# A change to a kernel

A Trainium2 kernel in raw Bass for eight cores. Each change is traced through the code before it is run; then its result is given, and at the end why.

## The inputs

From the reference program:

~~~python
D_MODEL = 1024
BATCH = 8
SEQ = 2048
DEPTH = 2
DEC_BATCH = 128
DEC_SEQ = 1
PAST_LEN = 16384
PAGE_SIZE = 128
N_MIXERS = 2
N_POOL_LAYERS = (DEPTH + N_MIXERS - 1) // N_MIXERS
N_CONV_LAYERS = DEPTH // N_MIXERS
POOL_WINDOWS = (2, 4, 8, 16)
N_POOL_GROUPS = len(POOL_WINDOWS)
POOL_GROUP = D_MODEL // N_POOL_GROUPS
POOL_STATE = max(POOL_WINDOWS) - 1
CONV_WIDTH = 3
CONV_STATE = CONV_WIDTH - 1
D_CONV = D_MODEL
D_FF = 4 * D_MODEL
N_MEM = 256
MEM_HEADS = 4
MEM_HEAD_DIM = D_MODEL // MEM_HEADS
EPS = 1e-6
kernel_name = "hybrid_pool_shortconv_memxattn_step"
def setup_inputs(seed: int = 0) -> dict:
    key = jax.random.key(seed)
    ks = jax.random.split(key, 24)
    f32 = jnp.float32
    nrm = lambda k, shape, s: jax.random.normal(k, shape, f32) * s
    gain = lambda k, shape: 1.0 + 0.05 * jax.random.normal(k, shape, f32)
    mem_shape = (DEPTH, DEC_BATCH, N_MEM, MEM_HEADS, MEM_HEAD_DIM)
    return {
        "x_prompt": nrm(ks[0], (BATCH, SEQ, D_MODEL), 1.0),
        "x_sample": nrm(ks[1], (DEC_BATCH, DEC_SEQ, D_MODEL), 1.0),
        "state_pool": nrm(ks[2], (N_POOL_LAYERS, DEC_BATCH, POOL_STATE, D_MODEL), 1.0),
        "state_conv": nrm(ks[3], (N_CONV_LAYERS, DEC_BATCH, CONV_STATE, D_CONV), 1.0),
        "cache_mem_k": nrm(ks[4], mem_shape, 1.0),
        "cache_mem_v": nrm(ks[5], mem_shape, 1.0),
        "mem_prompt": nrm(ks[6], (BATCH, N_MEM, D_MODEL), 1.0),
        "g_mix": gain(ks[7], (DEPTH, D_MODEL)),
        "g_attn": gain(ks[8], (DEPTH, D_MODEL)),
        "g_mem": gain(ks[9], (DEPTH, D_MODEL)),
        "g_ffn": gain(ks[10], (DEPTH, D_MODEL)),
        "g_final": gain(ks[11], (D_MODEL,)),
        "w_pool": nrm(ks[12], (N_POOL_LAYERS, N_POOL_GROUPS, POOL_GROUP, POOL_GROUP), POOL_GROUP ** -0.5),
        "pool_scale": 0.5 + 0.1 * jax.random.normal(ks[13], (N_POOL_LAYERS, D_MODEL), f32),
        "w_conv_in": nrm(ks[14], (N_CONV_LAYERS, D_MODEL, 3 * D_CONV), D_MODEL ** -0.5),
        "w_conv": nrm(ks[15], (N_CONV_LAYERS, CONV_WIDTH, D_CONV), CONV_WIDTH ** -0.5),
        "w_conv_out": nrm(ks[16], (N_CONV_LAYERS, D_CONV, D_MODEL), D_CONV ** -0.5),
        "w_q": nrm(ks[17], (DEPTH, D_MODEL, D_MODEL), D_MODEL ** -0.5),
        "w_kv": nrm(ks[18], (DEPTH, D_MODEL, 2 * D_MODEL), D_MODEL ** -0.5),
        "w_o": nrm(ks[19], (DEPTH, D_MODEL, D_MODEL), D_MODEL ** -0.5),
        "w_up": nrm(ks[20], (DEPTH, D_MODEL, D_FF), D_MODEL ** -0.5),
        "w_down": nrm(ks[21], (DEPTH, D_FF, D_MODEL), D_FF ** -0.5),
    }
~~~

## The kernel

This version passes the check below. Parts that the changes do not touch are left out, as marked.

~~~python
import contextlib
from bisect import bisect_right
import numpy as np
import concourse.bass as bass
import concourse.mybir as mybir
from concourse.bass_utils import run_bass_kernel_spmd
F32 = mybir.dt.float32
BF16 = mybir.dt.bfloat16
AF = mybir.ActivationFunctionType
ALU = mybir.AluOpType
AX = mybir.AxisListType
PE, ACT, DVE, POOL, SP = "pe", "act", "dve", "pool", "sp"
NCORES = 8
D = 1024
NCH = 8
SEQ = 2048
NS = 16
NTOK = SEQ + NS
NMEM = 256
EPS = 1e-6
PSB = 1 << 24
MEM_BYTES = 212736
TILES = [(0, 416, 416, 0), (416, 416, 416, 0), (832, 416, 416, 0), (1248, 416, 416, 0), (1664, 400, 384, 16)]
NT = len(TILES)
TW = 416
R_MIX, R_ATTN, R_MEM, R_FFN, R_FINAL, R_PSCALE, R_WCONV = 0, 2, 4, 6, 8, 9, 10
NGV = 13
NBC = 4 * 160 + 4 * 48
TAIL = 128
POOL_WINDOWS = (2, 4, 8, 16)
N_ATT_S = (7, 8)
NQC = 4
class V:
    __slots__ = ("ap", "ivs", "excl")
    def __init__(self, ap, ivs, excl=False):
        self.ap, self.ivs, self.excl = ap, ivs, excl
class Op:
    __slots__ = ("eng", "kind", "fn", "chan", "idx", "sig", "val", "cwaits", "dwaits")
class Seg:
    __slots__ = ("w", "rc", "rd")
    def __init__(self):
        self.w, self.rc, self.rd = None, {}, []
    def copy(self):
        s = Seg()
        s.w, s.rc, s.rd = self.w, dict(self.rc), list(self.rd)
        return s
class Tracker:
    def __init__(self):
        self.bounds = [0, 1 << 40]
        self.segs = [Seg()]
    def _split(self, x):
        i = bisect_right(self.bounds, x) - 1
        if self.bounds[i] == x:
            return i
        self.bounds.insert(i + 1, x)
        self.segs.insert(i + 1, self.segs[i].copy())
        return i + 1
# ... lines 58 to 72 left out
class Prog:
    def __init__(self):
        self.q = {e: [] for e in (PE, ACT, DVE, POOL, SP)}
        self.tr = Tracker()
        self.chan_count = {}
        self.last = {}
    def add(self, eng, kind, fn, reads, writes, chan=None, after=()):
        op = Op()
        op.eng, op.kind, op.fn, op.chan = eng, kind, fn, chan
# ... lines 82 to 84 left out
        for v in reads:
            for lo, hi in v.ivs:
                self.tr.access(lo, hi, op, v.excl, deps)
        for v in writes:
            for lo, hi in v.ivs:
                self.tr.access(lo, hi, op, True, deps)
        deps.update(after)
        deps.discard(op)
        cw, dw = {}, {}
# ... lines 94 to 110 left out
def _prod(xs):
    r = 1
    for x in xs:
        r *= x
    return r
def build_program():
    nc = bass.Bass("TRN2", target_bir_lowering=False)
    P = Prog()
    def din(name, shape):
        return nc.dram_tensor(name, list(shape), F32, kind="ExternalInput").ap()
    def dout(name, shape):
        return nc.dram_tensor(name, list(shape), F32, kind="ExternalOutput").ap()
# ... lines 123 to 149 left out
    q_d = nc.dram_tensor("qrows", [2, NQC, NS, D], BF16, kind="Internal").ap()
    memn_d = nc.dram_tensor("memn1", [128, NCH * NMEM], BF16, kind="Internal").ap()
    es = contextlib.ExitStack()
    MEM = es.enter_context(nc.sbuf_tensor("MEM", [128, MEM_BYTES // 2], BF16))
    PS = es.enter_context(nc.psum_tensor("PS", [128, 8, 512], F32))
    def DV(ap):
        return V(ap, [])
    class T:
        def __init__(self, off, dt, shape):
            assert off % 4 == 0
            self.off, self.dt, self.shape = off, dt, tuple(shape)
            self.esz = 4 if dt == F32 else 2
            n = _prod(shape)
# ... lines 163 to 173 left out
            for d in reversed(shape):
                st.append(s)
                s *= d
            self.strides = tuple(reversed(st))
        def __call__(self, *idx, p=None):
            idx = list(idx) + [slice(None)] * (len(self.shape) - len(idx))
            rng = []
            for i, d in zip(idx, self.shape):
                if isinstance(i, int):
                    rng.append((i, i + 1))
                else:
# ... lines 185 to 187 left out
                    rng.append((a, b))
            key = (slice(None) if p is None else slice(p[0], p[1]),) + tuple(idx)
            ap = self.ap[key]
            k = len(self.shape)
            while k > 1 and rng[k - 1] == (0, self.shape[k - 1]):
                k -= 1
            ivs = []
            def rec(dim, base):
                if dim == k - 1:
                    a, b = rng[dim]
                    lo = base + a * self.strides[dim]
                    hi = base + b * self.strides[dim]
                    ivs.append((self.off + lo * self.esz, self.off + hi * self.esz))
                    return
                for i in range(rng[dim][0], rng[dim][1]):
                    rec(dim + 1, base + i * self.strides[dim])
            rec(0, 0)
            return V(ap, ivs)
    def sl(a, b):
        return slice(a, b)
    def PSv(bank, a, b, m=128):
        return V(PS[0:m, bank, a:b], [(PSB + bank * 2048, PSB + (bank + 1) * 2048)], excl=True)
    def PSr(bank, pat, m=128, **kw):
        return V(PS[0:m, bank, :].rearrange(pat, **kw), [(PSB + bank * 2048, PSB + (bank + 1) * 2048)], excl=True)
    def PSr2(bank):
        return V(PS[:, bank, 0:NCH * NS].rearrange("p (c b) -> p c b", c=NCH), PSv(bank, 0, 1).ivs, True)
    bank_ctr = [0]
    bank_mod = [7]
    def nxt():
        b = bank_ctr[0] % bank_mod[0]
        bank_ctr[0] += 1
        return b
    top = [0]
    def palloc(dt, shape):
        t = T(top[0], dt, shape)
        top[0] += (t.nbytes + 63) // 64 * 64
        return t
    X = palloc(F32, [NCH, NTOK])
# ... lines 226 to 228 left out
    SLOT = [palloc(BF16, [NCH, D]) for _ in range(3)]
    IDF = palloc(F32, [128])
    IDB = palloc(BF16, [128])
    ONESB = palloc(BF16, [128])
    G = palloc(F32, [NCH, 16])
    HALO = palloc(F32, [NCH, 2])
    SS = palloc(F32, [4, 8])
    PBZ = [palloc(BF16, [8, NS]) for _ in range(2)]
    QS = palloc(BF16, [D])
    OB = T(QS.off, BF16, [256])
    RDS = palloc(F32, [1])
    OTS = palloc(BF16, [NCH, NS])
    PALL = T(OTS.off, BF16, [8, NS])
    SCR0 = top[0]
    SLOT += [palloc(BF16, [NCH, D]) for _ in range(2)]
    SCRB = top[0]
    SCR_BYTES = MEM_BYTES - SCR0
    class Scratch:
        def __init__(self, at=SCR0):
            self.top = at
        def alloc(self, dt, shape):
            t = T(self.top, dt, shape)
            self.top += (t.nbytes + 63) // 64 * 64
            assert self.top <= MEM_BYTES, ("scratch overflow", self.top - SCR0, SCR_BYTES)
            return t
    def mm(out, lhsT, rhs, start, stop):
        P.add(PE, "c", lambda e, o=out.ap, l=lhsT.ap, r=rhs.ap: e.matmul(out=o, lhsT=l, rhs=r, start=start, stop=stop),
              [lhsT, rhs], [out])
    def mmx(out, lhsT, rhs, start, stop, is_transpose=False):
        P.add(PE, "c", lambda e, o=out.ap, l=lhsT.ap, r=rhs.ap: e.matmul(out=o, lhsT=l, rhs=r, start=start, stop=stop,
                                                                   is_transpose=is_transpose, skip_group_check=True),
              [lhsT, rhs], [out])
    def tp(out, in_, ident):
        P.add(PE, "c", lambda e, o=out.ap, i=in_.ap, d=ident.ap: e.transpose(out=o, in_=i, identity=d), [in_, ident], [out])
    def dot(out, in0, in1, acc):
        P.add(DVE, "c", lambda e, o=out.ap, a=in0.ap, b=in1.ap, c=acc.ap: e.scalar_tensor_tensor(
            out=o, in0=a, scalar=1.0, in1=b, op0=ALU.mult, op1=ALU.mult, accum_out=c), [in0, in1], [acc])
    def sumsq(out, in_, acc):
        P.add(ACT, "c", lambda e, o=out.ap, i=in_.ap, a=acc.ap: e.activation(out=o, in_=i, func=AF.Square, accum_out=a), [in_], [out, acc])
    def recip(out, in_):
        P.add(DVE, "c", lambda e, o=out.ap, i=in_.ap: e.reciprocal(out=o, in_=i), [in_], [out])
    def act(out, in_, func, scale=1.0, bias=0.0):
        rd = [in_]
        sc = scale
        if isinstance(scale, V):
            rd.append(scale)
            sc = scale.ap
        P.add(ACT, "c", lambda e, o=out.ap, i=in_.ap: e.activation(out=o, in_=i, func=func, bias=bias, scale=sc), rd, [out])
    def stt(out, in0, scalar, in1, op0, op1, eng=DVE):
        rd = [in0, in1]
        sc = scalar
        if isinstance(scalar, V):
            rd.append(scalar)
            sc = scalar.ap
        P.add(eng, "c", lambda e, o=out.ap, a=in0.ap, b=in1.ap: e.scalar_tensor_tensor(out=o, in0=a, scalar=sc, in1=b, op0=op0, op1=op1),
              rd, [out])
    def tt(out, in0, in1, op, eng=DVE):
        P.add(eng, "c", lambda e, o=out.ap, a=in0.ap, b=in1.ap: e.tensor_tensor(out=o, in0=a, in1=b, op=op), [in0, in1], [out])
    def tsc(out, in0, s1, op0, eng=DVE):
        rd = [in0]
        sc = s1
        if isinstance(s1, V):
            rd.append(s1)
            sc = s1.ap
        P.add(eng, "c", lambda e, o=out.ap, a=in0.ap: e.tensor_scalar(out=o, in0=a, scalar1=sc, scalar2=None, op0=op0), rd, [out])
    def cp(out, in_, eng=DVE):
        if eng == ACT:
            P.add(ACT, "c", lambda e, o=out.ap, i=in_.ap: e.copy(out=o, in_=i), [in_], [out])
        else:
            P.add(eng, "c", lambda e, o=out.ap, i=in_.ap: e.tensor_copy(out=o, in_=i), [in_], [out])
    def red(out, in_, eng=DVE):
        P.add(eng, "c", lambda e, o=out.ap, i=in_.ap: e.tensor_reduce(out=o, in_=i, axis=AX.X, op=ALU.add), [in_], [out])
    def memset(out, val, eng=DVE):
        P.add(eng, "c", lambda e, o=out.ap: e.memset(o, val), [], [out])
    def dma(q, out, in_, chan, after=()):
        return P.add(q, "d", lambda e, o=out.ap, i=in_.ap: e.dma_start(out=o, in_=i), [in_], [out], chan=chan, after=after)
    evac_ctr = [0]
    def evac_eng():
        evac_ctr[0] += 1
        return ACT if evac_ctr[0] % 2 else DVE
    def wsrc_sq(ap2d):
        return ap2d.rearrange("(kc p) e -> p kc e", p=128)
# ... lines 311 to 325 left out
    def claim(name, at=None):
        i = slot_free.pop(0) if at is None else at
        if at is not None:
            slot_free.remove(at)
        slot_of[name] = i
        return SLOT[i]
    def free(*names):
        for name in names:
            slot_free.append(slot_of.pop(name))
    USLOT = [T(U3OFF + i * NCH * D * 2, BF16, [NCH, D]) for i in range(2)]
    def load_u(name, i):
        dma(POOL, USLOT[i](), DV(wsrc_sq(wsrc[name])), f"wu{i}")
        return USLOT[i]
    def load(name, at=None):
        t = claim(name, at)
        dma(POOL, t(), DV(wsrc_sq(wsrc[name])), f"w{slot_of[name]}")
    pieces = []
    def load_slowly(name):
        pieces.extend((name, kc) for kc in range(NCH))
    def trickle():
        if pieces:
            name, kc = pieces.pop(0)
            if kc == 0:
                claim(name)
            dma(POOL, W(name)(kc), DV(wsrc_sq(wsrc[name])[:, kc, :]), f"w{slot_of[name]}")
    def W(name):
        return SLOT[slot_of[name]]
    dma(SP, IDF(), DV(ident_d), "ci")
    memset(ONESB(), 1.0)
    memset(HALO(), 0.0)
    BUF = [T(SCRB + i * NCH * TW * 2, BF16, [NCH, TW]) for i in range(4)]
    def norm_a(ti, U, n=None, parts=1):
        c0 = TILES[ti][0]
        n = n or TILES[ti][1]
        w = NCH // parts
        for a in range(0, NCH, w):
            act(U(sl(a, a + w), sl(0, n)), X(sl(a, a + w), sl(c0, c0 + n)), AF.Square)
    def norm_b(ti, grow, U, RSTD, n=None):
        norm_r(ti, U, RSTD, n)
        norm_s(ti, grow, U, RSTD, n)
    def norm_p(ti, U, RSTD, n=None):
        n = n or TILES[ti][1]
        bk = nxt()
        for i in range(2):
            for h in range(4):
                mmx(V(PS[32 * h:32 * h + 32, bk, 0:n], PSv(bk, 0, 1).ivs, True), ONESB(sl(0, 32)), U(4 * i + h, sl(0, n)), i == 0, i == 1)
        hi, lo = [T(RSTD.off + i * n * 2, BF16, [n]) for i in range(2)]
        cp(hi(), PSv(bk, 0, n), eng=ACT)
        tt(lo(), PSv(bk, 0, n), hi(), ALU.subtract)
    def norm_r(ti, U, RSTD, n=None):
        n = n or TILES[ti][1]
        bk = nxt()
        for i in range(2):
            mm(PSv(bk, 0, n), ONESB(), T(RSTD.off + i * n * 2, BF16, [n])(), i == 0, i == 1)
        act(PSv(bk, 0, n), PSv(bk, 0, n), AF.Ln, scale=1.0 / (32 * D), bias=EPS)
        act(RSTD(sl(0, n)), PSv(bk, 0, n), AF.Exp, scale=-0.5)
    def norm_s(ti, grow, U, RSTD, n=None, cs=range(NCH)):
        c0 = TILES[ti][0]
        n = n or TILES[ti][1]
        for c in cs:
            stt(U(c, sl(0, n)), X(c, sl(c0, c0 + n)), G(c, sl(grow, grow + 1)), RSTD(sl(0, n)), ALU.mult, ALU.mult)
# ... lines 387 to 389 left out
    def project(Wt, memn, dst, st, od, k, chan):
        bk = nxt()
        for j in range(2):
            c = 2 * k + j
            for kc in range(NCH):
                mm(PSv(bk, j * NMEM, (j + 1) * NMEM), Wt(kc, sl(c * 128, (c + 1) * 128)), memn(kc), kc == 0, kc == NCH - 1)
        cp(st(), PSv(bk, 0, 2 * NMEM), eng=ACT)
        cp(dst, V(st.ap.rearrange("p (j n) -> p j n", j=2), st().ivs), eng=DVE)
        dma(SP, DV(od[2 * k * 128:(2 * k + 2) * 128, :].rearrange("(j p) n -> p j n", p=128)),
            V(st.ap.rearrange("p (j n) -> p j n", j=2), st().ivs), chan)
    def prelude():
        bank_mod[0] = 8
        su = Scratch(U3OFF)
        MEMN = su.alloc(BF16, [NCH, NMEM])
        SQJ = su.alloc(BF16, [D])
        TR = su.alloc(BF16, [NCH, NMEM])
        ST = [su.alloc(F32, [512]) for _ in range(3)]
        PLB = [su.alloc(BF16, [NCH, 128]) for _ in range(2)]
        WQT = [su.alloc(BF16, [NCH, 128]) for _ in range(2)]
        UTM = [su.alloc(BF16, [D]) for _ in range(2)]
# ... lines 410 to 412 left out
        XSR, UCB = b1.alloc(F32, [D]), b1.alloc(BF16, [D])
        UF = T(BUF[2].off, F32, [D])
        SCB = T(BUF[3].off, F32, [4, 256])
        STB = [b3.alloc(BF16, [D]) for _ in range(2)]
        UTM += [b3.alloc(BF16, [D]), T(BUF[2].off + UF.nbytes, BF16, [D])]
        PLS = b3.alloc(BF16, [NCH, NS])
        assert b3.top <= BUF[3].off + BUF[3].nbytes and b1.top <= BUF[1].off + BUF[1].nbytes
        STAT = T(SCRB + 4 * NCH * TW * 2, F32, [3, 20])
        SK, SQ_, SV, SO, SQK = [claim(nm) for nm in ("wk0", "wq0", "wv0", "wo0", "wqk0")]
        sv = Scratch(SV.off)
        XB = [sv.alloc(F32, [D]) for _ in range(4)]
        XB = XB[0:2] + [T(BUF[i].off, F32, [D]) for i in range(3)] + XB[2:4]
        NXB = len(XB)
        so = Scratch(SO.off)
        BANDS = so.alloc(BF16, [NBC])
        WP = so.alloc(BF16, [2, 4, 256])
        WPS = so.alloc(BF16, [2, 4, 256])
        GBC = so.alloc(F32, [D])
        MEMN1 = T(GBC.off, BF16, [NCH, NMEM])
        sk = Scratch(SQK.off)
        MR = [sk.alloc(F32, [D]) for _ in range(2)]
        WPF = [sk.alloc(F32, [4, 256]) for _ in range(2)]
        def st_(row, i, p=None):
            return STAT(row, sl(i, i + 1), p=p)
        def xrow(tb):
            return XB[tb % NXB]()
        def xload(tb):
            dma(SP, xrow(tb), DV(x_d[tb * 128:(tb + 1) * 128, :]), f"x{tb % NXB}")
        def rstd(i, p=None):
            act(st_(1, i, p), st_(0, i, p), AF.Ln, scale=1.0 / D, bias=EPS)
            act(st_(2, i, p), st_(1, i, p), AF.Exp, scale=-0.5)
        memset(STAT(), 1.0)
        act(st_(0, 19), st_(0, 18), AF.Exp)
        xload(0)
        dma(SP, GV2(p=(0, NGV)), DV(gv_d), "c")
        xload(1)
        dma(POOL, BANDS(), DV(bands_d), "wp")
        for cc in range(2):
            dma(POOL, WPF[cc](), DV(wpool_d[cc].rearrange("p (g e) -> p g e", g=4)), "wpf")
        dma(POOL, SCB(), DV(gv_d[R_PSCALE:R_PSCALE + 1, :].broadcast_to([128, D])), "wpf")
        xload(2)
        xload(3)
        for nb in range(2):
            dma(SP, MR[nb](), DV(mem_d[nb * 128:(nb + 1) * 128, :]), "mr")
        for tb in range(4, NXB):
            xload(tb)
        cp(IDB(), IDF())
        def gains():
            bk = nxt()
            for c in range(NCH):
                tp(PSv(bk, c * 16, c * 16 + NGV), GV2(sl(c * 128, (c + 1) * 128), p=(0, NGV)), V(IDF.ap[0:NGV, 0:NGV], IDF().ivs))
            cp(G(sl(0, NCH), sl(0, NGV)), V(PS[:, bk, 0:128].rearrange("p (c r) -> p c r", c=NCH)[:, :, 0:NGV], PSv(bk, 0, 1).ivs, True))
        def poolw():
            for cc in range(2):
                for g in range(4):
                    stt(WP(cc, g), WPF[cc](g), G(2 * g + cc, sl(R_MIX, R_MIX + 1)), SCB(g), ALU.mult, ALU.mult)
        def weights():
            dma(POOL, SK(), DV(wsrc_sq(wsrc["wk0"])), f"w{slot_of['wk0']}", after=(P.last[ACT],))
        def poolws():
            for cc in range(2):
                tt(WPS(cc), WPF[cc](), SCB(), ALU.mult, eng=POOL)
            dma(POOL, SQ_(), DV(wsrc_sq(wsrc["wq0"])), f"w{slot_of['wq0']}")
            for i in range(2):
                dma(POOL, STB[i](p=(0, 120)), DV(spool_d[i * 120:(i + 1) * 120, :]), "stb")
        def stA(tb):
            u = UTM[tb % 4]
            sumsq(u(), xrow(tb), st_(0, tb))
            rstd(tb)
            tsc(u(), xrow(tb), st_(2, tb), ALU.mult)
        def last_rows():
            tb = 15
            pr = (96, 128)
            stt(UF(p=pr), XB[tb % NXB](p=pr), st_(2, tb, pr), GBC(p=pr), ALU.mult, ALU.mult)
            dma(SP, DV(npp_d), UF(p=(113, 128)), "uf")
        def stB(tb):
            bks = [nxt(), nxt()]
# ... lines 489 to 502 left out
        def stC(tb):
# ... lines 504 to 519 left out
            if tb == 11:
                dma(SP, GBC(), DV(gv_d[R_MIX:R_MIX + 1, :].broadcast_to([128, D])), "gbc")
                dma(SP, XSR(p=(0, NS)), DV(xs_d), "xsr")
            if tb == 15:
                last_rows()
                dma(POOL, SV(), DV(wsrc_sq(wsrc["wv0"])), f"w{slot_of['wv0']}")
        def mem_stats():
            for nb in range(2):
                sumsq(SQJ(), MR[nb](), st_(0, 16 + nb))
                rstd(16 + nb)
                tsc(MR[nb](), MR[nb](), st_(2, 16 + nb), ALU.mult)
        def mem_turn(half):
# ... lines 532 to 544 left out
            if half == 1:
                spill.append(dma(SP, DV(memn_d), V(MEMN1.ap.rearrange("p c n -> p (c n)"), MEMN1().ivs), "spill"))
        st_ctr = [0]
        def kv(name, od, k):
            i = st_ctr[0] % 3
            st_ctr[0] += 1
            project(W(name), MEMN, TR(sl(2 * k, 2 * k + 2)), ST[i], od[0], k, f"rst{i}")
        def wq_turn(dc):
            wt = WQT[dc % 2]
            for half in range(2):
                bk = nxt()
                for j in range(4):
                    c = half * 4 + j
                    mm(PSv(bk, j * 128, (j + 1) * 128), W("wq0")(dc, sl(c * 128, (c + 1) * 128)), IDB(), True, True)
                cp(wt(sl(half * 4, half * 4 + 4)), PSr(bk, "p (j t) -> p j t", j=4), eng=evac_eng())
        def foldk(dc):
            wt = WQT[dc % 2]
            for hp in range(2):
                bk = nxt()
                for hh in range(2):
                    for j in range(2):
                        c = 4 * hp + 2 * hh + j
                        mm(PSv(bk, hh * 256, (hh + 1) * 256), wt(c), TR(c), j == 0, j == 1)
                cp(SQK(dc, sl(hp * 512, (hp + 1) * 512)), PSv(bk, 0, 512), eng=evac_eng())
        def foldv(h, nb):
            for half in range(2):
                bk = nxt()
                for j in range(2):
                    c = 2 * h + j
                    mm(PSv(bk, 0, 512), TR(c, sl(nb * 128, (nb + 1) * 128)), W("wo0")(c, sl(half * 512, (half + 1) * 512)), j == 0, j == 1)
                cp(W("vwo0")(2 * h + nb, sl(half * 512, (half + 1) * 512)), PSv(bk, 0, 512), eng=evac_eng())
        P16 = (0, NS)
        def samples_a():
            bk = nxt()
            for c in range(NCH):
                tp(PSv(bk, c * 16, c * 16 + 16), XSR(sl(c * 128, (c + 1) * 128), p=P16), V(IDF.ap[0:NS, 0:NS], IDF().ivs))
            cp(X(sl(0, NCH), sl(SEQ, NTOK)), V(PS[:, bk, 0:128].rearrange("p (c r) -> p c r", c=NCH), PSv(bk, 0, 1).ivs, True))
            sumsq(UCB(p=P16), XSR(p=P16), st_(0, 18, P16))
            rstd(18, P16)
            stt(XSR(p=P16), XSR(p=P16), st_(2, 18, P16), GBC(p=P16), ALU.mult, ALU.mult)
            cp(UCB(p=P16), XSR(p=P16))
            dma(SP, DV(nps_d[:, 14, :]), XSR(p=P16), "ucf")
        def samples_b():
            bk = nxt()
            for c in range(NCH):
                wi = c // 2
                sb = 640 + wi * 48
                out = PSv(bk, c * 16, c * 16 + 16)
                mm(out, STB[0](sl(c * 128, (c + 1) * 128), p=(0, 120)), BANDS(sl(sb, sb + 16), p=(0, 120)), True, False)
                mm(out, STB[1](sl(c * 128, (c + 1) * 128), p=(0, 120)), BANDS(sl(sb + 16, sb + 32), p=(0, 120)), False, False)
                mm(out, UCB(sl(c * 128, (c + 1) * 128), p=P16), BANDS(sl(sb + 32, sb + 48), p=P16), False, True)
            cp(PLS(), V(PS[:, bk, 0:128].rearrange("p (c b) -> p c b", c=NCH), PSv(bk, 0, 1).ivs, True), eng=ACT)
        def samples_c():
            bk = nxt()
            for g in range(4):
                for j in range(2):
                    ec = 2 * g + j
                    for cc in range(2):
                        mm(PSv(bk, ec * 16, ec * 16 + 16), WPS(cc, g, sl(j * 128, (j + 1) * 128)), PLS(2 * g + cc), cc == 0, cc == 1)
            xv = X(sl(0, NCH), sl(SEQ, NTOK))
            tt(xv, V(PS[:, bk, 0:128].rearrange("p (c b) -> p c b", c=NCH), PSv(bk, 0, 1).ivs, True), xv, ALU.add)
            dma(POOL, SO(), DV(wsrc_sq(wsrc["wo0"])), f"w{slot_of['wo0']}")
        extra = {s: [] for s in range(20)}
# ... lines 608 to 613 left out
        for k in range(4):
            extra[13 + k].append(lambda k=k: kv("wk0", mk_d, k))
        extra[11].append(lambda: norm_a(0, BUF[0], parts=2))
        extra[12].append(lambda: norm_p(0, BUF[0], RSTDE))
# ... lines 618 to 633 left out
        for dc in range(NCH):
# ... lines 635 to 641 left out
            if dc == 5:
                samples_c()
        late.extend(lambda k=k: kv("wv0", mv_d, k) for k in range(4))
        late.extend(lambda h=h, nb=nb: foldv(h, nb) for h in range(4) for nb in range(2))
    RSTDE = T(U3OFF + U3_BYTES - TW * 4, F32, [TW])
    RSTDQ = T(QS.off, F32, [TW])
    SEQS = [[0, 4, 1, 2, 3]] * 2
    def first_norm(l, RSTD):
        norm_b(SEQS[l][0], R_ATTN + l, BUF[0], RSTD)
    def kv1_fill():
        TRK = T(BUF[1].off, BF16, [NCH, NMEM])
        TRV = [T(BUF[1].off + TRK.nbytes, BF16, [4, NMEM]), T(QS.off, BF16, [4, NMEM])]
# ... lines 654 to 656 left out
        def begin():
            load("wk1")
            s = Scratch(claim("kvx").off)
            mem["n"] = s.alloc(BF16, [NCH, NMEM])
            mem["st"] = [s.alloc(F32, [512]) for _ in range(2)]
            n = mem["n"]
            dma(SP, V(n.ap.rearrange("p c n -> p (c n)"), n().ivs), DV(memn_d), "memn", after=tuple(spill))
        def kv(name, od, dst, k):
            project(W(name), mem["n"], dst[k // 2](sl(k % 2 * 2, k % 2 * 2 + 2)), mem["st"][k % 2], od[1], k, f"kst{k % 2}")
        def foldk(dc):
            for hp in range(2):
                bk = nxt()
                for hh in range(2):
                    for j in range(2):
                        c = 4 * hp + 2 * hh + j
                        mm(PSv(bk, hh * 256, (hh + 1) * 256), W("wqT1")(c, sl(dc * 128, (dc + 1) * 128)), TRK(c), j == 0, j == 1)
                cp(W("wqk1")(dc, sl(hp * 512, (hp + 1) * 512)), PSv(bk, 0, 512), eng=evac_eng())
        def foldv(h, nb):
            for half in range(2):
                bk = nxt()
                for j in range(2):
                    c = 2 * h + j
                    mm(PSv(bk, 0, 512), TRV[c // 4](c % 4, sl(nb * 128, (nb + 1) * 128)),
                       W("wo1")(c, sl(half * 512, (half + 1) * 512)), j == 0, j == 1)
                cp(W("vwo1")(2 * h + nb, sl(half * 512, (half + 1) * 512)), PSv(bk, 0, 512), eng=evac_eng())
        def swap(old, new):
            free(old)
            load(new)
        def need_slot(fn):
            fn.need = True
            return fn
        trk = [T(TRK.off + hf * 4 * NMEM * 2, BF16, [4, NMEM]) for hf in range(2)]
        items.append(begin)
        items += [None] * 7
        items += [lambda k=k: kv("wk1", mk_d, trk, k) for k in range(4)]
        items.append(lambda: swap("wk1", "wv1"))
        items += [None] * 6
        items += [lambda k=k: kv("wv1", mv_d, TRV, k) for k in range(4)]
        items.append(lambda: swap("wv1", "wqT1"))
        items += [None] * 3
        def mid_k():
            free("kvx")
            claim("wqk1")
        items.append(mid_k)
        items += [None] * 4
        items += [lambda dc=dc: foldk(dc) for dc in range(NCH)]
        items.append(lambda: swap("wqT1", "wo1"))
        items.append(need_slot(lambda: claim("vwo1")))
        items += [None] * 4
        items += [lambda h=h, nb=nb: foldv(h, nb) for h in range(4) for nb in range(2)]
        items.append(lambda: swap("wo1", "cin_b"))
        return items
    conv = {}
    CUT = [BUF[1], BUF[0]]
    def conv_nA(ti):
        norm_a(ti, CUT[ti % 2], parts=2)
    def conv_nP(ti):
        norm_p(ti, CUT[ti % 2], RSTDQ)
    def conv_nB(ti):
        norm_b(ti, R_MIX + 1, CUT[ti % 2], RSTDQ)
    def conv_begin():
        bank_mod[0] = 8
        s2 = Scratch(claim("convx").off)
        conv["gate"] = [s2.alloc(BF16, [NCH, TW]), BUF[2]]
        conv["ch"] = [s2.alloc(F32, [2 + TW]) for _ in range(2)]
        conv["sct"] = s2.alloc(F32, [NCH, NS, 2])
        conv["nc"] = s2.alloc(F32, [NCH, 2 + NS])
        conv["stg"] = s2.alloc(F32, [D])
        assert s2.top <= W("convx").off + W("convx").nbytes
        g = Scratch(BUF[3].off)
        conv["gc"] = [g.alloc(F32, [TW]) for _ in range(2)]
        conv["acc"] = [g.alloc(F32, [TW]) for _ in range(2)]
    def conv_state():
        STG, SCT = conv["stg"], conv["sct"]
        dma(SP, STG(p=(0, 32)), DV(sconv_d), "stg0")
        dma(SP, DV(ncs_d[:, 0, :]), DV(sconv_d.rearrange("(b j) d -> b j d", j=2)[:, 1, :]), "d2d")
    def conv_state2():
        STG, SCT = conv["stg"], conv["sct"]
        bk = nxt()
        for c in range(NCH):
            tp(PSv(bk, c * 32, (c + 1) * 32), STG(sl(c * 128, (c + 1) * 128), p=(0, 32)), V(IDF.ap[0:32, 0:32], IDF().ivs))
        cp(SCT(), V(PS[:, bk, 0:256].rearrange("p (c b j) -> p c b j", c=NCH, b=NS), PSv(bk, 0, 1).ivs, True))
    def conv_in(ti, mid):
        c0, n, npmt, ns = TILES[ti]
        last = ti == NT - 1
        ut, gate = CUT[ti % 2], conv["gate"][ti % 2]
        CH, GC, ACC, SCT = conv["ch"], conv["gc"], conv["acc"], conv["sct"]
        Wb, Wc, Wh = W("cin_b"), conv["cin_c"], conv["cin_h"]
        for c in range(NCH):
            k = c % 2
            bb, bc_, bh = nxt(), nxt(), nxt()
            for bkx, Wt in ((bc_, Wc), (bh, Wh), (bb, Wb)):
                for kc in range(NCH):
                    mm(PSv(bkx, 0, n), Wt(kc, sl(c * 128, (c + 1) * 128)), ut(kc, sl(0, n)), kc == 0, kc == NCH - 1)
            cp(GC[k](sl(0, n)), PSv(bc_, 0, n), eng=ACT)
            cp(CH[k](sl(0, 2)), HALO(c))
            tt(CH[k](sl(2, 2 + n)), PSv(bh, 0, n), GC[k](sl(0, n)), ALU.mult)
            act(ACC[k](sl(0, n)), CH[k](sl(2, 2 + n)), AF.Copy, scale=G(c, sl(R_WCONV + 2, R_WCONV + 3)))
            stt(ACC[k](sl(0, npmt)), CH[k](sl(1, 1 + npmt)), G(c, sl(R_WCONV + 1, R_WCONV + 2)), ACC[k](sl(0, npmt)),
                ALU.mult, ALU.add)
            stt(ACC[k](sl(0, npmt)), CH[k](sl(0, npmt)), G(c, sl(R_WCONV + 0, R_WCONV + 1)), ACC[k](sl(0, npmt)),
                ALU.mult, ALU.add)
            if last:
                for j in range(2):
                    stt(ACC[k](sl(npmt, n)), SCT(c, sl(0, NS), 1 - j), G(c, sl(R_WCONV + 1 - j, R_WCONV + 2 - j)),
                        ACC[k](sl(npmt, n)), ALU.mult, ALU.add)
                cp(conv["nc"](c), CH[k](sl(npmt, npmt + 2 + NS)))
            else:
                cp(HALO(c), CH[k](sl(npmt, npmt + 2)))
            tt(gate(c, sl(0, n)), PSv(bb, 0, n), ACC[k](sl(0, n)), ALU.mult)
            mid(c)
    def conv_out(ti):
        c0, n, npmt, ns = TILES[ti]
        Wco, gate = W("cout"), conv["gate"][ti % 2]
        for ec in range(NCH):
            bk = nxt()
            for kc in range(NCH):
                mm(PSv(bk, 0, n), Wco(kc, sl(ec * 128, (ec + 1) * 128)), gate(kc, sl(0, n)), kc == 0, kc == NCH - 1)
            tt(X(ec, sl(c0, c0 + n)), PSv(bk, 0, n), X(ec, sl(c0, c0 + n)), ALU.add)
    def conv_phase():
        conv_begin()
        for ti in range(NT):
            def mid(c, ti=ti):
                if c == 0 and ti:
                    conv_out(ti - 1)
                if ti == 0 and c == 2:
                    conv_state()
                if ti == 1 and c == 1:
                    conv_state2()
                if c == 1 and ti == NT - 1:
                    norm_a(SEQS[1][0], BUF[0], parts=2)
                if c == 2 and 0 < ti < NT - 1:
                    conv_nA(ti + 1)
                if c == (0 if ti == 0 else 2 if ti == NT - 1 else 3):
                    if ti == NT - 1:
                        norm_p(SEQS[1][0], BUF[0], RSTDQ)
                    else:
                        conv_nP(ti + 1)
                if c == (2 if ti == 0 else 3 if ti == NT - 1 else 5):
                    first_norm(1, RSTDQ) if ti == NT - 1 else conv_nB(ti + 1)
            conv_in(ti, mid)
        free("cin_b")
        load("wq1")
    def conv_tail():
        conv_out(NT - 1)
        free("cout")
        load_slowly("up1_0")
    def conv_tail2():
        STG, NCV = conv["stg"], conv["nc"]
        bks = [nxt(), nxt()]
        for c in range(NCH):
            tp(PSv(bks[c // 4], (c % 4) * 128, (c % 4 + 1) * 128, m=2 + NS), NCV(c), IDF())
        for hf in range(2):
            cp(STG(sl(hf * 512, (hf + 1) * 512), p=(0, 2 + NS)), PSv(bks[hf], 0, 512, m=2 + NS), eng=evac_eng())
        dma(SP, DV(ncp_d), STG(p=(0, 2)), "stg0")
        dma(SP, DV(ncs_d[:, 1, :]), STG(p=(2, 2 + NS)), "stg0")
        free("convx")
        load_slowly("dn1_0")
    def attn_phase(l, fill=()):
        bank_ctr[0] = bank_ctr[0] % 8 % 7
        bank_mod[0] = 7
        su = Scratch(U3OFF)
        KSU = [su.alloc(F32, [D]) for _ in range(4)]
        VSU = [su.alloc(BF16, [2, D]) for _ in range(2)]
        RD = [su.alloc(F32, [TW]) for _ in range(2)]
        RSTD = T(RSTDE.off, F32, [TW])
        assert su.top <= RSTD.off
        WQK, VWO = W(f"wqk{l}"), W(f"vwo{l}")
        KSA = [T(WQK.off + i * 4096, F32, [D]) for i in range(4)]
        qst = []
        QBU = [T(QS.off, BF16, [D]), T(U3OFF + 4 * 4096 + 2 * 4160 + 2 * TW * 4, BF16, [D])]
        assert QBU[1].off + QBU[1].nbytes <= RSTDE.off and su.top <= QBU[1].off
        QBA = [QBU[0], T(VWO.off + 2 * 4160, BF16, [D])]
        VSA = [T(VWO.off + i * 4160, BF16, [2, D]) for i in range(2)]
        WOS = T(WQK.off, BF16, [NCH, D])
        s2 = Scratch(SCRB)
        BT = [s2.alloc(BF16, [NCH, TW]) for _ in range(2)]
        PT = [s2.alloc(BF16, [NCH, TW]) for _ in range(2)]
        RSTDM = T(BT[0].off, F32, [TW])
        R = [T(BT[0].off + (i + 1) * TW * 4, F32, [TW]) for i in range(3)]
        H = [PT[1], PT[0]]
        HS = s2.alloc(BF16, [NCH, NS])
        seq = SEQS[l]
        n_last = TILES[NT - 1][1]
        n_att = N_ATT_S[l]
        OBK = 7
        def stage(b):
            return (KSU, VSU, "u") if b < n_att else (KSA, VSA, "a")
        def N2a(k):
            norm_a(seq[k], BT[k % 2])
        def N2p(k):
            norm_p(seq[k], BT[k % 2], RSTD)
        def N2b(k):
            norm_b(seq[k], R_ATTN + l, BT[k % 2], RSTD)
        def QSAMP():
            Wq = W(f"wq{l}")
            npmt = TILES[NT - 1][2]
            for hf in range(2):
                bk = nxt()
                for kc in range(NCH):
                    mm(PSv(bk, 0, 512, m=NS), BT[1](kc, sl(npmt, npmt + NS)), Wq(kc, sl(hf * 512, (hf + 1) * 512)), kc == 0, kc == NCH - 1)
                cp(QS(sl(hf * 512, (hf + 1) * 512), p=(0, NS)), PSv(bk, 0, 512, m=NS), eng=ACT)
            for r in range(NQC):
                qst.append(dma(SP, DV(q_d[l, r]), QS(p=(0, NS)), "qst"))
            SDQ(0)
            free(f"wq{l}")
            load_slowly(f"up{l}_1" if l else "up0_0")
        def S(k, mid):
            n = TILES[seq[k]][2]
            ut, pt = BT[k % 2], PT[k % 2]
            def den(h):
                bd = nxt()
                for x in range(2):
                    mm(PSv(bd, 0, n), ONESB(), pt(2 * h + x, sl(0, n)), x == 0, x == 1)
                act(PSv(bd, 0, n), PSv(bd, 0, n), AF.Ln)
                act(RD[h % 2](sl(0, n)), PSv(bd, 0, n), AF.Exp, scale=-1.0)
                for x in range(2):
                    tt(pt(2 * h + x, sl(0, n)), pt(2 * h + x, sl(0, n)), RD[h % 2](sl(0, n)), ALU.mult)
            for m in range(NCH):
                bk = nxt()
                for kc in range(NCH):
                    mm(PSv(bk, 0, n), WQK(kc, sl(m * 128, (m + 1) * 128)), ut(kc, sl(0, n)), kc == 0, kc == NCH - 1)
                act(pt(m, sl(0, n)), PSv(bk, 0, n), AF.Exp, scale=1.0 / 16.0)
                if m % 2 == 1 and m > 1:
                    den(m // 2 - 1)
                mid(m)
            return lambda: den(3)
        def O(k, mid):
            c0, _, n, _ = TILES[seq[k]]
            pt = PT[k % 2]
            for ec in range(NCH):
                bk = nxt()
                for m in range(NCH):
                    mm(PSv(bk, 0, n), VWO(m, sl(ec * 128, (ec + 1) * 128)), pt(m, sl(0, n)), m == 0, m == NCH - 1)
                tt(X(ec, sl(c0, c0 + n)), PSv(bk, 0, n), X(ec, sl(c0, c0 + n)), ALU.add)
                mid(ec)
        def SDK(b):
            KS, _, nm = stage(b)
            for x in range(2):
                i = (2 * b + x) % 4
                dma(SP, KS[i](), DV(ck_d[l, b, x * 128:(x + 1) * 128, :]), f"k{nm}{i}")
        def SDQ(b):
            w = 128 // NQC
            for r in range(NQC):
                dma(SP, (QBU if b < n_att else QBA)[b % 2](p=(r * w, (r + 1) * w)), DV(q_d[l, r, b:b + 1, :].broadcast_to([w, D])), f"qb{b % 2}", after=tuple(qst))
        def SDV(b):
            _, VS, nm = stage(b)
            v = VS[b % 2]
            for x in range(2):
                dma(POOL, v(x), DV(cv_d[l, b, x * 128:(x + 1) * 128, :]), f"v{nm}{b % 2}")
        def SA(b):
            KS, _, _ = stage(b)
            qb = (QBU if b < n_att else QBA)[b % 2]
            for x in range(2):
                for h in range(4):
                    kv = KS[(2 * b + x) % 4](sl(h * 256, (h + 1) * 256))
                    dot(kv, kv, qb(sl(h * 256, (h + 1) * 256)), SS(b % 4, sl(x * 4 + h, x * 4 + h + 1)))
            memset(PBZ[b % 2](), 0.0, eng=POOL)
        def SE(b):
            act(PBZ[b % 2](sl(0, 8), b), SS(b % 4), AF.Exp, scale=1.0 / 16.0)
            act(PALL(sl(0, 8), b), SS(b % 4), AF.Exp, scale=1.0 / 16.0)
        def SB(b):
            _, VS, _ = stage(b)
            for x in range(2):
                for h in range(4):
                    mmx(V(PS[32 * h:32 * h + NS, OBK, 0:256], PSv(OBK, 0, 1).ivs, True), PBZ[b % 2](x * 4 + h),
                        VS[b % 2](x, sl(h * 256, (h + 1) * 256)), b == 0 and x == 0, b == NS - 1 and x == 1)
        def sample(b):
            last = n_att - 1 if b < n_att else NS - 1
            if b not in (0, n_att):
                SB(b - 1)
            if b < last:
                SDK(b + 1)
                SDV(b + 1)
                SDQ(b + 1)
            SA(b)
        def fin_a():
            bk = nxt()
            for x in range(2):
                for h in range(4):
                    mmx(V(PS[32 * h:32 * h + NS, bk, 0:1], PSv(bk, 0, 1).ivs, True), PALL(x * 4 + h), ONESB(sl(0, 1)), x == 0, x == 1)
            for h in range(4):
                p = (32 * h, 32 * h + NS)
                pv = lambda a, b_: V(PS[p[0]:p[1], OBK, a:b_], PSv(OBK, 0, 1).ivs, True)
                recip(RDS(p=p), V(PS[p[0]:p[1], bk, 0:1], PSv(bk, 0, 1).ivs, True))
                tsc(OB(p=p), pv(0, 256), RDS(p=p), ALU.mult)
        def fin_b():
            for h in range(4):
                p = (32 * h, 32 * h + NS)
                bk = nxt()
                for j in range(2):
                    mm(PSv(bk, j * NS, (j + 1) * NS), OB(sl(j * 128, (j + 1) * 128), p=p),
                       V(IDB.ap[p[0]:p[1], p[0]:p[1]], IDB().ivs), True, True)
                cp(OTS(sl(2 * h, 2 * h + 2)), V(PS[:, bk, 0:2 * NS].rearrange("p (j b) -> p j b", j=2), PSv(bk, 0, 1).ivs, True),
                   eng=evac_eng())
        XSM = X(sl(0, NCH), sl(SEQ, NTOK))
        def small(Wt, rhs):
            bk = nxt()
            for ec in range(NCH):
                for kc in range(NCH):
                    mm(PSv(bk, ec * NS, (ec + 1) * NS), Wt(kc, sl(ec * 128, (ec + 1) * 128)), rhs(kc), kc == 0, kc == NCH - 1)
            return bk
        def fin_c():
            tt(XSM, PSr2(small(WOS, OTS)), XSM, ALU.add)
            act(HS(), XSM, AF.Square)
        U4 = U3[NT - 1]
        npm = TILES[NT - 1][2]
        def fin_n():
            bk = nxt()
            for c in range(NCH):
                mm(PSv(bk, 0, NS), ONESB(), HS(c), c == 0, c == NCH - 1)
            act(PSv(bk, 0, NS), PSv(bk, 0, NS), AF.Ln, scale=1.0 / D, bias=EPS)
            act(RSTDM(sl(0, NS)), PSv(bk, 0, NS), AF.Exp, scale=-0.5)
            for c in range(NCH):
                stt(U4(c, sl(npm, npm + NS)), X(c, sl(SEQ, NTOK)), G(c, sl(R_FFN + l, R_FFN + l + 1)), RSTDM(sl(0, NS)), ALU.mult, ALU.mult)
        def mini_a():
            bk = small(W(f"up{l}_0"), lambda kc: U4(kc, sl(npm, npm + NS)))
            r = R[0](sl(0, NCH * NS))
            act(r, PSv(bk, 0, NCH * NS), AF.Relu)
            tt(HS(), V(R[0].ap[:, 0:NCH * NS].rearrange("p (c b) -> p c b", c=NCH), r.ivs),
               V(R[0].ap[:, 0:NCH * NS].rearrange("p (c b) -> p c b", c=NCH), r.ivs), ALU.mult)
        def mini_b():
            tt(XSM, PSr2(small(W(f"dn{l}_0"), HS)), XSM, ALU.add)
        rc = [0]
        def N3a(ti):
            norm_a(ti, BT[1] if ti == 0 else U3[ti], TILES[ti][2])
        def N3p(ti):
            norm_p(ti, BT[1] if ti == 0 else U3[ti], RSTDM if ti > 1 else RSTD, TILES[ti][2])
        def N3b(ti):
            norm_b(ti, R_FFN + l, BT[1] if ti == 0 else U3[ti], RSTDM if ti > 1 else RSTD, TILES[ti][2])
        def stA(q, ti, j, mid=None):
            c0, n, npmt, ns = TILES[ti]
            n = npmt if q == 0 else n
            Wu = W(f"up{l}_{q}")
            h = H[j % 2]
            u = BT[1] if q == 0 and ti == 0 else U3[ti]
            for fc in range(NCH):
                bk = nxt()
                for kc in range(NCH):
                    mm(PSv(bk, 0, n), Wu(kc, sl(fc * 128, (fc + 1) * 128)), u(kc, sl(0, n)), kc == 0, kc == NCH - 1)
                r = R[rc[0] % 3]
                rc[0] += 1
                act(r(sl(0, n)), PSv(bk, 0, n), AF.Relu)
                if q == 0:
                    act(h(fc, sl(0, n)), r(sl(0, n)), AF.Square)
                else:
                    tt(h(fc, sl(0, n)), r(sl(0, n)), r(sl(0, n)), ALU.mult)
                if mid is not None:
                    mid(fc)
        def stB(q, ti, j, mid=None, cols=None):
            c0, n, npmt, ns = TILES[ti]
            n = npmt if q == 0 else n
            a0, a1 = cols or (0, n)
            Wd = W(f"dn{l}_{q}")
            h = H[j % 2]
            for ec in range(NCH):
                bk = nxt()
                for fc in range(NCH):
                    mm(PSv(bk, 0, a1 - a0), Wd(fc, sl(ec * 128, (ec + 1) * 128)), h(fc, sl(a0, a1)), fc == 0, fc == NCH - 1)
                tt(X(ec, sl(c0 + a0, c0 + a1)), PSv(bk, 0, a1 - a0), X(ec, sl(c0 + a0, c0 + a1)), ALU.add)
                if summed[0] is not None:
                    summed[0](ec)
                if mid is not None:
                    mid(ec)
        if l == 1:
            SDK(0)
            SDV(0)
        def pre_of(b, first):
            return (lambda: SE(b - 1)) if b > first else None
        todo = [(pre_of(b, 0), lambda b=b: sample(b)) for b in range(n_att)]
        todo.append((pre_of(n_att, 0), lambda: SB(n_att - 1)))
        def step():
            if todo:
                todo.pop(0)[1]()
        def pre():
            if todo and todo[0][0] is not None:
                todo[0][0]()
        for k in range(NT):
            def mid_s(m, k=k):
                if m % 2 and k:
                    trickle()
                if l == 0 and (k == 1 or k == 0 and m > 3):
                    late.pop(0)()
                if k == 0:
                    if l == 1 and m == 1:
                        conv_tail()
                    if m == 1:
                        N2a(1)
                    if m == 3:
                        N2p(1)
                    if m == 5:
                        N2b(1)
                    if l == 1 and m == 6:
                        conv_tail2()
                    return
                if k == 1 and m == 0:
                    N2p(2)
                if k == 1 and m == 2:
                    N2b(2)
                if l == 0 and k == 1:
                    return
                if m == 3:
                    pre()
                if m == 5:
                    step()
            if k == 1:
                QSAMP()
                den3()
                if l == 0:
                    free("wv0")
                    load_slowly("dn0_0")
            den3 = S(k, mid_s)
            if l == 0 and k == 1:
                free("wo0")
                load_slowly("up0_1")
                SDK(0)
                SDV(0)
            if k + 2 < NT:
                N2a(k + 2)
            elif k + 2 == NT:
                N3a(0)
            if k > 0:
                def mid_k(ec, k=k, den3=den3):
                    if ec == 0:
                        den3()
                    if ec % 2 == 0:
                        trickle()
                    if ec == 1:
                        pre()
                    if ec == 3:
                        step()
                    if k < NT - 1:
                        if ec == 4:
                            N2p(k + 2) if k + 2 < NT else N3p(0)
                        if ec == 7:
                            N2b(k + 2) if k + 2 < NT else N3b(0)
                O(k - 1, mid_k)
        SDK(n_att)
        def mid_o(ec):
            if ec == 0:
                N3a(1)
            if ec % 2 == 0:
                trickle()
            if ec == 1:
                pre()
            if ec == 3:
                step()
            if ec == 4:
                N3p(1)
            if ec == 6:
                N3b(1)
        O(NT - 1, mid_o)
        assert not todo and not pieces
        SDV(n_att)
        SDQ(n_att)
        yield
        todo = [(pre_of(b, n_att), lambda b=b: sample(b)) for b in range(n_att, NS)]
        def last_k():
            SB(NS - 1)
            free(f"vwo{l}")
            load(f"dn{l}_1")
            dma(POOL, WOS(), DV(wsrc_sq(wo_d[l])), "wos")
            if l == 0:
                dma(SP, DV(nps_d[:, 0:14, :]), DV(spool_d.rearrange("(b j) d -> b j d", j=15)[:, 1:15, :]), "d2d")
        def settle():
            mini_b()
            free(f"wqk{l}", f"up{l}_0", f"dn{l}_0")
            load(f"up{l}_2")
        todo.append((pre_of(NS, n_att), last_k))
        todo += [(None, f) for f in (fin_a, fin_b, fin_c, fin_n, mini_a, settle)]
        items = [(q, ti) for q in range(4) for ti in range(NT)]
        def mid_m(c):
            if c == 1:
                pre()
            if c == 3:
                step()
            if (c in (1, 4, 6) or pace or l == 1 and c == 3 and len(fill) > 2) and not todo and fill:
                f = fill[0]
                if not (hasattr(f, "need") and not slot_free):
                    fill.pop(0)
                    if f is not None:
                        f()
# ... lines 1139 to 1166 left out
    def finish_phase():
        OUT, RST = [], []
# ... lines 1169 to 1172 left out
        ctr = [0]
        def store(a, b, out, k, cuts, qs=(SP, SP)):
            m = min(b, SEQ)
            for o_d, u0, u1, o0, nm in ((y_d, a, m, 0, "y"), (ys_d, max(a, SEQ) - SEQ, b - SEQ, max(a, SEQ), "ys")):
                if u1 > u0:
                    t0 = max(o0 - a, 0)
                    for i, (c0, c1) in enumerate(cuts if nm == "y" else [(0, NCH)]):
                        dma(qs[(nm != "y" or i) % 2], DV(o_d.rearrange("(c p) t -> p c t", p=128)[:, c0:c1, u0:u1]),
                            out(sl(c0, c1), sl(t0, t0 + u1 - u0)), f"{nm}{k}{c0}")
        def block(a, b, SQ):
# ... lines 1183 to 1185 left out
            RS = RST[k]
            out = OUT[k] if n == TW else T(OUT[k].off, F32, [NCH, n])
            def sq(c):
                if c % 2:
                    act(SQ(sl(c - 1, c + 1)), X(sl(c - 1, c + 1), sl(a, b)), AF.Square)
            def scale(cs):
                for c in cs:
                    stt(out(c), X(c, sl(a, b)), G(c, sl(R_FINAL, R_FINAL + 1)), RS(sl(0, n)), ALU.mult, ALU.mult)
                if len(cs) == 2:
                    store(a, b, out, k, [(cs[0], cs[1] + 1)])
                else:
                    store(a, b, out, k, [(0, 4), (4, 8)], (SP, ACT))
            return sq, lambda: norm_p(0, SQ, RS, n), lambda: norm_r(0, SQ, RS, n), scale, RS
        def tile(ti):
            sq, p, r, scale, _ = block(TILES[ti][0], TILES[ti][0] + TILES[ti][1], U3[ti])
            return sq, [p, None, r] + [lambda c=c: scale((c, c + 1)) for c in range(0, NCH, 2)]
        def rest():
            t0, n = TILES[NT - 1][0], TILES[NT - 1][1]
            sq, p, r, scale, _ = block(t0 + TAIL, t0 + n, T(U3[NT - 1].off, BF16, [NCH, n - TAIL]))
            return sq, [p, None, None, r], lambda: scale(range(NCH))
        def last():
            t0 = TILES[NT - 1][0]
            SQ = T(U3[NT - 1].off + NCH * (TILES[NT - 1][1] - TAIL) * 2, BF16, [NCH, TAIL])
            sq, _, _, scale, RS = block(t0, t0 + TAIL, SQ)
            def stat():
                bk = nxt()
                for c in range(NCH):
                    mm(PSv(bk, 0, TAIL), ONESB(), SQ(c), c == 0, c == NCH - 1)
                act(PSv(bk, 0, TAIL), PSv(bk, 0, TAIL), AF.Ln, scale=1.0 / D, bias=EPS)
                act(RS(sl(0, TAIL)), PSv(bk, 0, TAIL), AF.Exp, scale=-0.5)
            return sq, stat, lambda: scale(range(NCH))
# ... lines 1217 to 1251 left out
    sems = {e: es.enter_context(nc.semaphore(f"s_{e}")) for e in (PE, ACT, DVE, POOL)}
    chans = {c: es.enter_context(nc.semaphore(f"c_{c}")) for c in P.chan_count}
    for e in (PE, ACT, DVE, POOL, SP):
        cnt = 0
        for op in P.q[e]:
# ... lines 1257 to 1259 left out
    def emit(name, e):
        known = {}
        for op in P.q[name]:
# ... lines 1263 to 1275 left out
            elif op.sig:
                ins.then_inc(sems[name], 1)
        if name == SP:
            for ch, cnt in P.chan_count.items():
                if known.get(("c", ch), 0) < cnt * 16:
                    e.wait_ge(chans[ch], cnt * 16)
    with nc.Block() as block:
        @block.tensor
        def _(e):
            emit(PE, e)
        @block.scalar
        def _(e):
            emit(ACT, e)
        @block.vector
        def _(e):
            emit(DVE, e)
        @block.gpsimd
        def _(e):
            emit(POOL, e)
        @block.sync
        def _(e):
            emit(SP, e)
    es.close()
    stats = {k: len(v) for k, v in P.q.items()}
    return nc, stats
_CACHE = {}
# ... lines 1302 to 1364 left out
~~~

## The check

Each version is built for the chip and then run in the instruction-level simulator with its race detector on. The run must end, and the outputs must be finite and agree with the reference within bounds. A version can fail by a data race, a semaphore race, a deadlock, NaN or inf, wrong values, a read of memory that it has not written, or a refusal by the build. The simulator fills memory that was never written with NaN and refuses most reads of bytes that still belong to an earlier tile. The race detector takes semaphore waits and drains, with what follows from them, as order. Queue order serves between TensorE's matmuls and transposes, except in the row-tile case below; on another engine it does not order a compute instruction's write after an earlier compute instruction's read, whatever the distance. It also counts as data races, when nothing orders them, two engines on one PSUM bank and 32-partition quadrant, reads included; two matmuls from different row tiles of one tiling mode into one bank and quadrant; and two Pool instructions in which different Q7 cores both read or both write the same 16 partitions, the cores being counted from each operand's start partition. A wait on an engine's compute instruction covers its earlier compute instructions. Most reads of SBUF or PSUM bytes last written under another tensor's name are refused, padding included.

## Change 1, to the kernel above

~~~diff
--- before.py
+++ after.py
@@ -897,8 +897,10 @@
                 dma(SP, KS[i](), DV(ck_d[l, b, x * 128:(x + 1) * 128, :]), f"k{nm}{i}")
         def SDQ(b):
             w = 128 // NQC
+            qb = (QBU if b < n_att else QBA)[b % 2]
             for r in range(NQC):
-                dma(SP, (QBU if b < n_att else QBA)[b % 2](p=(r * w, (r + 1) * w)), DV(q_d[l, r, b:b + 1, :].broadcast_to([w, D])), f"qb{b % 2}", after=tuple(qst))
+                own = qb(sl(r * D // NQC, (r + 1) * D // NQC)).ivs
+                dma(SP, V(qb.ap[r * w:(r + 1) * w], own), DV(q_d[l, r, b:b + 1, :].broadcast_to([w, D])), f"qb{b % 2}", after=tuple(qst))
         def SDV(b):
             _, VS, nm = stage(b)
             v = VS[b % 2]
@@ -910,7 +912,7 @@
             for x in range(2):
                 for h in range(4):
                     kv = KS[(2 * b + x) % 4](sl(h * 256, (h + 1) * 256))
-                    dot(kv, kv, qb(sl(h * 256, (h + 1) * 256)), SS(b % 4, sl(x * 4 + h, x * 4 + h + 1)))
+                    dot(kv, kv, V(qb(sl(h * 256, (h + 1) * 256)).ap, qb().ivs), SS(b % 4, sl(x * 4 + h, x * 4 + h + 1)))
             memset(PBZ[b % 2](), 0.0, eng=POOL)
         def SE(b):
             act(PBZ[b % 2](sl(0, 8), b), SS(b % 4), AF.Exp, scale=1.0 / 16.0)
~~~

### Trace

1. Diff, in order.
 - `SDQ` binds `qb` once: `QBU` or `QBA`, index `b % 2`.
 - Each of the four DMAs still writes partitions 32r to 32r+32 over all 1024 columns, on channel `qb{b%2}`. Its declared interval becomes `own`, 256 columns (512 bytes) starting at byte 512r of the tile.
 - `SA`: each `dot` reads the same 256 columns but declares all 2048 bytes of `qb`.
 - No new instruction, shape, bank or channel.

2. What the tracker sees. Intervals are byte offsets in a partition; `V(ap, ivs)` holds no partition range. Before, the four writes declared the same bytes and were ordered one after another. Now they are disjoint to the tracker, and physically disjoint too (0-32, 32-64, 64-96, 96-128). So the four need no order among themselves. Access patterns and partitions are unchanged, so legality is unchanged.

3. Does a `dot` see all four landed? `qb().ivs` spans the four quarters, so its dependencies hold all four DMAs. The largest count on `qb{b%2}` covers all four increments of 16, 64 for the first round. The wait arithmetic lies in left-out parts of `add` and `emit`. The Trainium skill's DMA page warns that intermediate counts on a shared semaphore prove nothing, but the readers need the full count. No fault is shown here.

4. Reuse of one tile: `SDQ(b+2)` after `SA(b)`. Every dot declares the full tile, so quarter r=0 already depends on the last dot of `SA(b)`. Ordered.

5. The declaration is now narrower than the write: r=0 declares bytes 0-512 but writes bytes 0-2048 on 32 partitions. Can an older access of bytes 512-2048 be missed? SP issues in order, so r=1 to 3 inherit what r=0 waited for; the exposed one is r=0, against accesses of the higher bytes. Each tile's first write has to be tested.

6. `QBU[0]` at `QS.off`: `QSAMP` writes QS in two halves, the `qst` DMAs read all of it, and `SDQ(0)` carries `after=tuple(qst)`. All older users of those bytes (`RSTDQ`, `TRV[1]` and `OB` among them) precede the QS writes. Closed by that `after`.

7. `QBU[1]` at U3OFF+28032: first written by `SDQ(1)` inside `sample(0)`, during `O(0, ...)`. SP has already waited for `qst`, behind the ACT copies of QS and the PE matmuls of `QSAMP`, so earlier PE work is covered. The printed lines between `QSAMP` and there show no other user of those bytes. Nothing is found here.

8. `QBA[1] = T(VWO.off + 2 * 4160, BF16, [D])`: bytes 8320 to 10368 of the VWO slot. A VWO row is 2048 bytes, so this is row m=4 from byte 128 to its end, plus the first 128 bytes of row 5. For l=0, `N_ATT_S[0]` is 7, so `SDQ(n_att)` after `O(NT - 1, mid_o)` picks `QBA[7 % 2]`, this tile.
 Last readers: `VWO(m, sl(ec * 128, (ec + 1) * 128))` in `O(4)`, 256 bytes per ec. Row 4 is read at bytes 0-256 for ec=0, 256-512 for ec=1, 512-768 for ec=2, 768-1024 for ec=3, and 1792-2048 for ec=7.
 r=0 declares row 4 bytes 128-640, so its latest PE reader is ec=2, m=4. Its DMA physically writes bytes 128-2048 of row 4 on partitions 0-32. The ec=3 to ec=7 matmuls with m=4 still read row 4 bytes 768-2048 on all partitions. Before the change the interval reached the ec=7 read and row 5.

9. Does anything else hold SP past ec=7? `SDK(7)` writes `KSA[2]` and `KSA[3]` in WQK, depends on `S(4)` reads, and is queued before `O(4)`. `todo` has eight entries, with 1+2+2+2 steps before `mid_o`, so the `step()` in `mid_o` runs only `SB(6)`, on PE. `trickle` and `SDV(7)` use the Pool queue. `qst` is long done. A wait on ec=2 covers earlier PE instructions only. r=1 likewise reaches only ec=4 (bytes 640-1152), and r=2 only ec=6. The order is really missing.

10. Other place: for l=1, `n_att` is 8, so `SDQ(8)` uses `QBA[0]`, safe by step 4; `SDQ(9)` writes `QBA[1]` with the same narrow declaration.

11. Weighing: the four-way split and the dots hold, but r=0 to r=2 of layer 0's `SDQ(7)` overwrite VWO row 4 with nothing ordering them after the later matmuls of `O(4)`. That holds on every schedule and ranks first; stale or corrupted weights would only be its consequence. Forecast: a data race between SP's DMA and TensorE in SBUF.

Verdict before the run: it fails with a data race (chance of passing: 4 in 100).

### Result

The version failed with a data race.

~~~text
RaceCondition: Single-core race (core 0)
WRITE(MEM) without proper synchronization with prior op READ(MEM) which is PE instruction #1769, but this WRITE is only synchronized with PE instructions through #1761. The current op is SDMA packets on HWDGE queue of SP (qSPDynamicHW) engines 0,1,2,3,4,5,6,7,8,9,10,11,12,13,14,15 (#81 on engine 0).
Prior Instruction I-2073 :  PE Matmult out=[dt.float32@PS_set:[[4096, 128], [1, 416]]] in=[dt.bfloat16@MEM_set+101248:[[106368, 128], [1, 416]], dt.bfloat16@MEM_set+54144:[[106368, 128], [1, 128]]] start_tensor_calc=False stop_tensor_calc=False tile_size=(128, 128) tile_position=(0, 0) 
Current Instruction I-17577 :  SP DMACopy out=[dt.bfloat16@MEM_set+53824:[[106368, 32], [1, 1024]]] in=[dt.bfloat16@qrows_set+7168:[[0, 32], [1, 1024]]] queue=qSPDynamicHW mode=Copy oob_is_err=True cce_op=AluOpType.bypass single_packet=False ant_dge_precooked=True  update:S[c_qb1]+=16
~~~

## Trying a fix

Step 8 found this. `qrows_set+7168` is layer 0, r=0, b=7. The write's start 53824 lies 64 elements into VWO row 4; the read's 54144 is that row's ec=3 block. PE #1769 is eight matmuls after #1761, which is ec=2, m=4.

~~~diff
--- before.py
+++ after.py
@@ -901,5 +901,5 @@
             for r in range(NQC):
                 own = qb(sl(r * D // NQC, (r + 1) * D // NQC)).ivs
-                dma(SP, V(qb.ap[r * w:(r + 1) * w], own), DV(q_d[l, r, b:b + 1, :].broadcast_to([w, D])), f"qb{b % 2}", after=tuple(qst))
+                dma(SP, V(qb.ap[r * w:(r + 1) * w], own), DV(q_d[l, r, b:b + 1, :].broadcast_to([w, D])), f"qb{b % 2}", after=tuple(qst) + ((P.last[PE],) if b == n_att else ()))
         def SDV(b):
             _, VS, nm = stage(b)
~~~

`SDQ(n_att)` now waits for the last matmul of `O(4)`, so every VWO read and `SB(n_att - 1)`, hence the older dots, precede it. SP order extends this to layer 1's `SDQ(9)`. The quarters stay disjoint. The awaited matmul is earlier in program order, so no cycle arises. The remaining risks are that `P.last` is set in a left-out line, and an undeclared overlap in layer 1 that the first fault hid. Chance of passing: 88 in 100.

The patched version passed the check.

The run confirms that the wait on `P.last[PE]` closes the race; the patched version was not run on a chip. It cures the fault and keeps the quarters disjoint. The wait reaches m=7 of ec=7, past the last overlapped read at m=4. That `P.last` holds the latest matmul rests on a left-out line, with `weights` as the printed precedent. Layer 1's `SDQ(9)` needs no mend of its own: it follows `SDQ(8)` on SP.

## Why change 1 failed

The rule comes from the code: `Tracker` orders accesses only by the byte intervals in `V.ivs`, whatever the access pattern touches. In the passing kernel, the `p=` slice narrowed only the partitions and declared the whole tile, so r=0 waited for the ec=7 reader of VWO row 4.

A chip would be harmed too: nothing keeps the DMA from overwriting weights still to be read.

The trace in hindsight. The forecast was right. Steps 8 and 9 decided it.

Step 5 is false in "the exposed one is r=0". Waits inherited from r=0 reach only ec=2, and r=1 and r=2 add only ec=4 and ec=6, so those two are exposed as well; step 9 says so. Step 7 is false for layer 1 in "during `O(0, ...)`": there `sample(0)` runs in `S(1)` at m=5.

Step 3 rested on left-out lines of `add` and `emit`. The result bears out step 9 on other SP waits: none reached the ec=3 read of row 4. The layer 1 `SDQ(9)` of step 10 was not reached by the failing run. In the patched version it stands on SP behind `SDQ(8)`, which waits for layer 1's `O(4)`.

To carry over. When a change narrows the declared interval of an access, compare it with the bytes that the access pattern really touches. Where bytes are left undeclared, look for another order against every conflicting access of them, starting with the tensors that the tile overlays.
